# Hybrid transformer block: two gated feed-forwards around forgetting attention and pooling

A Trainium2 kernel in Tile, and a series of changes to it. Each change is traced through the code, then its result is given.

The block keeps the residual `h` in SBUF with features on partitions and 272 tokens (16 meta tokens and 256 others) along each row, and runs a gated feed-forward, causal attention with a forget gate beside windowed pooling, an output projection and a second gated feed-forward. Most large matmul operands are split into a high and a low F32R part, and TensorE adds three products per tile in PSUM, while ScalarE and VectorE make the splits and evacuate the banks. The steps after the setup are queued in `items`, and `run` walks that list, issuing weight loads up to five ahead and splits two or three ahead of their use. The second feed-forward runs 2x2 block products with a seven-product scheme on some units, uses the eight `psq` slots, and turns `hs[d]` to put tokens on partitions before the down results are added. Pools with few slots per tag, together with tracked reads and writes, order the engines.

## The inputs

The reference program's inputs, by name, type and shape:

~~~text
x: float32 [1, 256, 2048]
meta_tokens: float32 [16, 2048]
ffn1_norm: float32 [1, 2048]
ffn1_w_gate: float32 [1, 2048, 5632]
ffn1_w_up: float32 [1, 2048, 5632]
ffn1_w_down: float32 [1, 5632, 2048]
mix_norm: float32 [1, 2048]
w_in: float32 [1, 2048, 4104]
b_forget: float32 [1, 8]
q_norm: float32 [1, 128]
k_norm: float32 [1, 128]
pool_w: float32 [1, 4, 256, 256]
pool_scale: float32 [1, 1024]
w_out: float32 [1, 2048, 2048]
ffn2_norm: float32 [1, 2048]
ffn2_w_gate: float32 [1, 2048, 5632]
ffn2_w_up: float32 [1, 2048, 5632]
ffn2_w_down: float32 [1, 5632, 2048]
~~~

## The kernel

This version passes the check below.

~~~python
from contextlib import ExitStack
import concourse.bass as bass
import concourse.tile as tile
from concourse import mybir
from concourse._compat import with_exitstack
from concourse.masks import make_causal_mask, make_identity
F32 = mybir.dt.float32
F32R = mybir.dt.float32r
BF16 = mybir.dt.bfloat16
AF = mybir.ActivationFunctionType
ALU = mybir.AluOpType
P = 128
D = 2048
ND = D // P
FF = 5632
NF = FF // P
META = 16
SEQ = 256
L = META + SEQ
NH = 8
EPS = 1e-6
HALF = 8
KHALVES = ((0, HALF), (HALF, ND))
THIRDS = ((0, 16), (16, 32), (32, 44))
WINDOWS = (2, 4, 8, 16)
G1, GM, G2, GQ, GK, PSC, BF = 0, 16, 32, 48, 49, 50, 58
NPAR = 64
GLO = 32
@with_exitstack
def hymba_block(ctx: ExitStack, tc: tile.TileContext, t, out: bass.AP):
    nc = tc.nc
    const = ctx.enter_context(tc.tile_pool(name="const", bufs=1))
    rawp = ctx.enter_context(tc.tile_pool(name="rawp", bufs=6))
    hip = ctx.enter_context(tc.tile_pool(name="hip", bufs=4))
    lop = ctx.enter_context(tc.tile_pool(name="lop", bufs=4))
    hsp = ctx.enter_context(tc.tile_pool(name="hsp", bufs=1, side="right"))
    first_x, first_g, first_t = (ctx.enter_context(ExitStack()) for _ in range(3))
    xp = first_x.enter_context(tc.tile_pool(name="xp", bufs=1, side="right"))
    gp = first_g.enter_context(tc.tile_pool(name="gp", bufs=1))
    tmp = first_t.enter_context(tc.tile_pool(name="tmp", bufs=2))
    tmp1 = first_t.enter_context(tc.tile_pool(name="tmp1", bufs=1))
    psa = first_t.enter_context(tc.tile_pool(name="psa", bufs=4, space=bass.MemoryType.PSUM))
    psb = first_t.enter_context(tc.tile_pool(name="psb", bufs=4, space=bass.MemoryType.PSUM))
    later_pools = {}
    def late_pool(key, **kw):
        later_pools[key] = ctx.enter_context(
            tc.tile_pool(name=key, reuse_waits="tile", **kw)
        )
    def ps_q(name):
        return later_pools["psq"].tile([P, 512], F32, tag="q", name=name)
    def ps_a(name):
        return ps_q(name) if "psq" in later_pools else psa.tile([P, 512], F32, tag="a", name=name)
    def ps_b(name):
        return ps_q(name) if "psq" in later_pools else psb.tile([P, 512], F32, tag="b", name=name)
    par = const.tile([P, NPAR], F32, tag="par", name="par")
    nc.sync.dma_start(out=par, in_=t["par"])
    zero = tmp.tile([P, L], F32, tag="ea", name="zero")
    nc.vector.memset(zero, 0.0)
    zero = zero.bitcast(BF16)
    warm = ps_a("warm")
    for _ in range(9):
        nc.tensor.matmul(warm, zero[:, :P], zero[:, :512], start=True, stop=True)
    ones = tmp.tile([P, L], F32, tag="eb", name="one")[:, :P]
    nc.vector.memset(ones, 1.0)
    onesr = const.tile([P, P], F32R, tag="onesr", name="onesr")
    nc.vector.tensor_copy(onesr, ones)
    ident = const.tile([P, P], F32, tag="ident", name="ident")
    make_identity(nc, ident)
    identb = const.tile([P, P], BF16, tag="identb", name="identb")
    make_identity(nc, identb)
    maskb = const.tile([P, P], BF16, tag="maskb", name="maskb")
    make_causal_mask(nc, maskb, mask_val=-1e30)
    nc.scalar.preload_act_table_set("natural_log_exp_and_others")
    hs = [hsp.tile([P, 4, L], F32, tag=f"h{q}", name=f"h{q}") for q in range(4)]
    h = [hs[k // 4][:, k % 4, :] for k in range(ND)]
    FIRST = ((0, 2), (2, 4), (4, 6), (6, 8), (8, 12), (12, 16))
    def load_h(k0, k1):
        nc.sync.dma_start(
            out=hs[k0 // 4][:, k0 % 4 : k0 % 4 + k1 - k0, :], in_=t["h0"][:, k0:k1, :]
        )
    def split(src, n, tag, scale=None, name=""):
        x = (xp if tag[0] == "x" else gp).tile([P, 2, L], F32R, tag=tag, name=name)[:, :, :n]
        hi, lo = x[:, 0, :], x[:, 1, :]
        if scale is None:
            nc.scalar.copy(hi, src)
            nc.vector.tensor_tensor(out=lo, in0=src, in1=hi.bitcast(F32), op=ALU.subtract)
        else:
            nc.scalar.activation(hi, src, AF.Copy, scale=scale)
            nc.vector.scalar_tensor_tensor(
                out=lo, in0=src, scalar=scale, in1=hi.bitcast(F32), op0=ALU.mult, op1=ALU.subtract
            )
        return x
    class Norm:
        def __init__(self, name, off):
            self.name, self.off, self.n, self.acc = name, off, L - off, None
            self.R = tmp1.tile([P, L], F32, tag="R", name=f"R_{name}")[:, : self.n]
        def add(self, i):
            sq = tmp.tile([P, L], F32, tag="sq", name=f"sq_{self.name}{i}")[:, : self.n]
            if self.acc is None:
                self.acc = tmp1.tile([P, L], F32, tag="acc", name=f"acc_{self.name}")[:, : self.n]
                nc.scalar.activation(self.acc, h[i][:, self.off :], AF.Square)
            else:
                nc.scalar.activation(sq, h[i][:, self.off :], AF.Square)
                nc.vector.tensor_add(self.acc, self.acc, sq)
        def finish(self):
            ps = ps_b(f"ps_{self.name}")[:, : self.n]
            nc.tensor.matmul(ps, onesr.bitcast(F32), self.acc, start=True, stop=True)
            v = tmp1.tile([P, L], F32, tag="nv", name=f"v_{self.name}")[:, : self.n]
            nc.vector.tensor_scalar(v, ps, 1.0 / D, EPS, op0=ALU.mult, op1=ALU.add)
            rsqrt(self.R, v, self.n, self.name)
    def rsqrt(out_, v, n, name):
        y = tmp1.tile([P, 2 * L], F32, tag="ry", name=f"ry_{name}")[:, :n]
        s = tmp1.tile([P, 2 * L], F32, tag="rs", name=f"rs_{name}")[:, :n]
        nc.scalar.activation(y, v, AF.Ln)
        nc.scalar.activation(y, y, AF.Exp, scale=-0.5)
        nc.vector.tensor_mul(s, y, y)
        nc.vector.scalar_tensor_tensor(out=s, in0=s, scalar=-0.5, in1=v, op0=ALU.mult, op1=ALU.mult)
        nc.vector.scalar_tensor_tensor(out=out_, in0=s, scalar=1.5, in1=y, op0=ALU.add, op1=ALU.mult)
    items = []
    def W(src, nk, fn, split=None, ahead=2):
        items.append(("w", src, nk, fn, split or split_w, ahead))
    def C(fn):
        items.append(("c", None, 0, fn, None, 0))
    def mm3(ps, whl, x, k, first, last, apart=True):
        wh, wl = whl[0][:, k, :], whl[1][:, k, :]
        n = x.shape[-1]
        if n != SEQ or not apart:
            nc.tensor.matmul(ps[:, :n], wh, x[:, 0, :], start=first, stop=False)
            nc.tensor.matmul(ps[:, :n], wh, x[:, 1, :], start=False, stop=False)
            nc.tensor.matmul(ps[:, :n], wl, x[:, 0, :], start=False, stop=last)
            return
        if last:
            nc.tensor.matmul(ps[:, SEQ:], wl, x[:, 0, :], start=False, stop=False)
        nc.tensor.matmul(
            ps.rearrange("p (a n) -> p a n", a=2), wh, x, start=first, stop=last
        )
        if not last:
            nc.tensor.matmul(ps[:, SEQ:], wl, x[:, 0, :], start=False, stop=False)
    def halves(ps, n, apart):
        return [ps[:, :SEQ], ps[:, SEQ:]] if apart else [ps[:, :n]]
    def total(ps, n, name):
        if n != SEQ:
            return ps[:, :n]
        s = tmp.tile([P, L], F32, tag="pw", name=name)[:, :SEQ]
        nc.vector.tensor_reduce(
            out=s, in_=ps.rearrange("p (a n) -> p n a", a=2), axis=mybir.AxisListType.X, op=ALU.add
        )
        return s
    def split_w(raw, name):
        nk = raw.shape[1]
        hi = hip.tile([P, HALF, P], F32R, tag="hi", name=f"hi{name}")[:, :nk, :]
        nc.scalar.copy(hi, raw)
        lo = lop.tile([P, HALF, P], F32R, tag="lo", name=f"lo{name}")[:, :nk, :]
        nc.vector.tensor_tensor(out=lo, in0=raw, in1=hi.bitcast(F32), op=ALU.subtract)
        return hi, lo
    def split_gates(raw, name):
        hi = hip.tile([P, HALF, P], F32R, tag="hi", name=f"hi{name}")
        nc.scalar.copy(hi, raw)
        src, dst = raw[:, :, GLO : GLO + NH], hi[:, :, GLO : GLO + NH]
        nc.vector.tensor_tensor(out=dst, in0=src, in1=dst.bitcast(F32), op=ALU.subtract)
        return hi, None
    def run(items):
        DMA_AHEAD = 5
        ws = [i for i, it in enumerate(items) if it[0] == "w"]
        loads, count = [], 0
        for i in ws:
            count += items[i][1] is not None
            loads.append(count)
        raws, splits = {}, {}
        st = {"d": 0, "s": 0}
        def do_dma():
            n = st["d"]
            _, src, nk, _, _, _ = items[ws[n]]
            if n % 4 == 0 and n < 4 * len(FIRST):
                load_h(*FIRST[n // 4])
            if src is not None:
                raw = rawp.tile([P, HALF, P], F32, tag="raw", name=f"raw{n}")[:, :nk, :]
                nc.sync.dma_start(out=raw, in_=src)
                raws[n] = raw
            st["d"] += 1
        def do_split():
            n = st["s"]
            splits[n] = items[ws[n]][4](raws.pop(n, None), n)
            st["s"] += 1
        n = 0
        for kind, _, _, fn, _, ahead in items:
            while st["d"] < len(ws) and loads[st["d"]] - loads[n] <= DMA_AHEAD:
                do_dma()
            if kind == "c":
                fn()
                continue
            while st["s"] < min(n + 1 + ahead, len(ws)):
                do_split()
            fn(splits.pop(n))
            n = min(n + 1, len(ws) - 1)
    def ffn(name, wgu, wd, x, norm, off, after, first=()):
        T = L - off
        g = {}
        def gate_up(js, pieces, before):
            pss = {}
            def start():
                for j in js:
                    pss[j, 0], pss[j, 1] = ps_a(f"{name}g{j}"), ps_b(f"{name}u{j}")
            C(start)
            for k0, k1 in pieces:
                C(lambda k0=k0, k1=k1: before(k0, k1))
                for j in js:
                    for w in range(2):
                        def mul(whl, j=j, w=w, k0=k0, k1=k1):
                            for k in range(k0, k1):
                                mm3(pss[j, w], whl, x[k], k - k0, k == 0, k == ND - 1)
                        hf = k0 // HALF
                        W(wgu[j, w, hf, :, k0 - hf * HALF : k1 - hf * HALF, :], k1 - k0, mul)
            def evac():
                for j in js:
                    a = tmp.tile([P, L], F32, tag="ea", name=f"{name}a{j}")[:, :T]
                    b = tmp.tile([P, L], F32, tag="eb", name=f"{name}b{j}")[:, :T]
                    nc.vector.tensor_mul(a, total(pss[j, 0], T, f"{name}ta{j}"), norm.R)
                    nc.scalar.activation(a, a, AF.Silu)
                    nc.vector.tensor_mul(b, total(pss[j, 1], T, f"{name}tb{j}"), norm.R)
                    nc.vector.tensor_mul(b, b, a)
                    g[j] = split(b, T, f"g{j % 16}", name=f"{name}s{j}")
            return evac
        def down(d, third):
            f0, f1 = THIRDS[third]
            pss = {}
            apart = T == SEQ and (third, d) != (len(THIRDS) - 1, ND - 1)
            for s in range(f0, f1, HALF):
                nk = min(HALF, f1 - s)
                def mul(whl, s=s, nk=nk):
                    if s == f0:
                        pss[0] = ps_a(f"{name}d{third}_{d}")
                    for k in range(s, s + nk):
                        mm3(pss[0], whl, g[k], k - s, k == f0, k == f1 - 1, apart)
                W(wd[s // HALF, d, :, :nk, :], nk, mul)
            def evac():
                for part in halves(pss[0], T, apart):
                    nc.vector.scalar_tensor_tensor(
                        out=h[d][:, off:], in0=part, scalar=0.5, in1=h[d][:, off:],
                        op0=ALU.mult, op1=ALU.add,
                    )
                if third == len(THIRDS) - 1:
                    after(d)
            C(evac)
        for third, (f0, f1) in enumerate(THIRDS):
            held = []
            j = f0
            while j < f1:
                if first and j == 0:
                    held.append(gate_up((0, 1), FIRST, first[0]))
                    held.append(gate_up((2,), KHALVES, first[1]))
                    j = 3
                else:
                    held.append(gate_up((j,), KHALVES, lambda k0, k1: None))
                    j += 1
                if len(held) > 1 or j == 1:
                    C(norm.finish)
                for evac in held:
                    C(evac)
                held = []
            for d in range(ND):
                down(d, third)
    x1 = {}
    norm1 = Norm("n1", 0)
    def prep1(k0, k1):
        for k in range(k0, k1):
            x1[k] = split(h[k], L, f"x{k}", scale=par[:, G1 + k : G1 + k + 1], name=f"x1_{k}")
    def add1(k0, k1):
        for k in range(k0, k1):
            norm1.add(k)
    x2 = {}
    nm = {}
    def after1(d):
        if d == 0:
            nm["mix"] = Norm("nm", 0)
        nm["mix"].add(d)
        x2[d] = split(h[d], L, f"x{d}", scale=par[:, GM + d : GM + d + 1], name=f"x2_{d}")
    ffn("f1", t["wgu1"], t["wd1"], x1, norm1, 0, after1, (prep1, add1))
    cu = {}
    heads = [dict() for _ in range(NH)]
    mix = {}
    def in_tile(j, evac, off=0):
        pss = {}
        for hf in range(2):
            def mul(whl, hf=hf):
                if hf == 0:
                    pss[0] = ps_a(f"z{j}")
                for k in range(HALF):
                    kk = hf * HALF + k
                    mm3(pss[0], whl, x2[kk][:, :, off:], k, kk == 0, kk == ND - 1)
            W(t["win"][j, hf], HALF, mul)
        C(lambda: evac(total(pss[0], L - off, f"zt{j}")))
    def gates_tile(evac):
        pss = {}
        for hf in range(2):
            def mul(whl, hf=hf):
                if hf == 0:
                    pss[0] = ps_a("zf")
                for k in range(HALF):
                    kk = hf * HALF + k
                    for part in range(2):
                        nc.tensor.matmul(
                            pss[0][:, :L], whl[0][:, k, :], x2[kk][:, part, :],
                            start=kk + part == 0, stop=kk == ND - 1 and part == 1,
                        )
            W(t["win"][32, hf], HALF, mul, split_gates)
        C(lambda: evac(pss[0][:, :L]))
    cu["k"] = tmp1.tile([P, 2, L], F32R, tag="cuk", name="cuk")
    v3s = [tmp1.tile([P, P], F32R, tag=f"v3_{i}", name=f"v3_{i}") for i in range(2)]
    p3 = tmp1.tile([P, SEQ], F32R, tag="p3", name="p3")
    def prepare():
        one = tmp.tile([P, L], F32, tag="sq", name="one2")
        nil = tmp.tile([P, L], F32, tag="sq", name="nil")
        nc.gpsimd.memset(one, 1.0)
        nc.gpsimd.memset(nil, 0.0)
        for pl in range(2):
            nc.scalar.copy(cu["k"][:, pl, :], one)
        for x in v3s + [p3]:
            nc.scalar.copy(x, nil[:, : x.shape[-1]])
    def st_cuq(hd):
        r = 32 * (hd % 4)
        q = gp.tile([P, 2, L], F32R, tag=f"g{NH + hd}", name=f"cuq{hd}")[:, 0, :SEQ]
        one = onesr.bitcast(F32)[:, :1]
        nc.scalar.activation(q, one.to_broadcast([P, SEQ]), AF.Copy, scale=0.0)
        nc.scalar.copy(q[r : r + 2, :], one[r : r + 2, :].to_broadcast([2, SEQ]))
        cu["q"][hd] = q
        for a, n in ((2, 0), (3, 1)):
            nc.gpsimd.dma_start(
                out=q[r + a : r + a + 1, :], in_=cu["c"][n][hd : hd + 1, META:]
            )
    def forget(ps):
        R = nm["mix"].R
        x, e, d, p = (
            tmp.tile([P, L], F32, tag=n, name=f"f_{n}")[:NH, :] for n in ("pz", "pz", "pm", "pm")
        )
        nc.scalar.copy(x, ps[GLO : GLO + NH, :])
        nc.vector.tensor_add(x, ps[:NH, :], x)
        nc.vector.tensor_mul(x, x, R[:NH, :])
        nc.vector.tensor_scalar_add(x, x, par[:NH, BF : BF + 1])
        nc.scalar.activation(e, x, AF.Abs)
        nc.scalar.activation(e, e, AF.Exp, scale=-1.0)
        nc.vector.tensor_scalar_add(d, e, 2.0)
        nc.vector.reciprocal(d, d)
        nc.vector.tensor_mul(e, e, d)
        nc.vector.tensor_mul(d, e, e)
        nc.vector.tensor_scalar_mul(p, d, 1.0 / 17)
        yield
        for c in (15, 13, 11, 9, 7, 5, 3):
            if c == 9:
                yield
            nc.vector.scalar_tensor_tensor(
                out=p, in0=p, scalar=1.0 / c, in1=d, op0=ALU.add, op1=ALU.mult
            )
        nc.vector.scalar_tensor_tensor(out=p, in0=p, scalar=1.0, in1=e, op0=ALU.add, op1=ALU.mult)
        yield
        nc.vector.tensor_scalar_min(x, x, 0.0)
        nc.vector.scalar_tensor_tensor(out=x, in0=p, scalar=-2.0, in1=x, op0=ALU.mult, op1=ALU.add)
        nc.vector.memset(p, 1.0)
        nc.vector.tensor_tensor_scan(
            out=d, data0=p, data1=x, initial=0.0, op0=ALU.mult, op1=ALU.add
        )
        yield
        c = [
            pool.tile([P, L], F32R, tag=tag, name=f"c{n}")[:NH, :]
            for n, (pool, tag) in enumerate(((tmp1, "cq0"), (tmp1, "cq1"), (tmp, "pr"), (tmp, "sq")))
        ]
        nc.scalar.copy(c[0], d)
        nc.vector.tensor_tensor(out=c[1], in0=d, in1=c[0].bitcast(F32), op=ALU.subtract)
        nc.scalar.activation(c[2], d, AF.Copy, scale=-1.0)
        nc.vector.scalar_tensor_tensor(
            out=c[3], in0=d, scalar=-1.0, in1=c[2].bitcast(F32), op0=ALU.mult, op1=ALU.subtract
        )
        for pl in range(2):
            for r, n in ((0, 2), (1, 3)):
                nc.gpsimd.dma_start(out=cu["k"][r:P:32, pl, :], in_=c[n][4 * pl : 4 * pl + 4, :])
        cu["c"], cu["q"] = c, {}
    M3 = 3 * META
    def thrice(src, tag, lo, name):
        x = tmp.tile([P, 2, M3], F32R, tag=tag, name=name)[:, : src.shape[1], :]
        hi = [i for i in range(3) if i != lo]
        for i in hi:
            nc.scalar.copy(x[:, :, i * META : (i + 1) * META], src)
        nc.vector.tensor_tensor(
            out=x[:, :, lo * META : (lo + 1) * META], in0=src,
            in1=x[:, :, hi[0] * META : (hi[0] + 1) * META].bitcast(F32), op=ALU.subtract,
        )
        return x
    def evac_kqv(hd, what):
        def f(ps):
            H = heads[hd]
            R = nm["mix"].R
            o = META if what == "q" else 0
            z = tmp.tile([P, L], F32, tag=f"z{what}", name=f"z{what}{hd}")[:, o:]
            nc.vector.tensor_mul(z, ps, R[:, o:])
            H[what] = z
            if what == "v":
                H["vm"] = thrice(z[:, None, :META], "vm", 1, f"vm{hd}")
            else:
                if "sq" not in H:
                    H["sq"] = tmp1.tile([P, 2 * L], F32, tag="nvkq", name=f"sqkq{hd}")
                part = slice(0, L) if what == "k" else slice(L, L + SEQ)
                nc.scalar.activation(H["sq"][:, part], z, AF.Square)
        return f
    gqs = const.tile([P, 1], F32, tag="gqs", name="gqs")
    nc.vector.tensor_scalar_mul(gqs, par[:, GQ : GQ + 1], 1.0 / (P ** 0.5))
    def st_sq(hd):
        H = heads[hd]
        n = L + SEQ
        sq = H["sq"][:, :n]
        sh, sl = (tmp1.tile([P, 2 * L], F32R, tag=f"sq{w}", name=f"sq{w}{hd}")[:, :n] for w in "hl")
        nc.scalar.copy(sh, sq)
        nc.vector.tensor_tensor(out=sl, in0=sq, in1=sh.bitcast(F32), op=ALU.subtract)
        H["sq"] = sh, sl
    def st_norm(hd):
        H = heads[hd]
        n = L + SEQ
        sh, sl = H["sq"]
        v = tmp1.tile([P, 2 * L], F32, tag="nvkq", name=f"nvkq{hd}")[:, :n]
        for part in (slice(0, L), slice(L, n)):
            m = part.stop - part.start
            ps = ps_b(f"nkq{hd}_{part.start}")[:, :m]
            nc.tensor.matmul(ps, onesr, sh[:, part], start=True, stop=False)
            nc.tensor.matmul(ps, onesr, sl[:, part], start=False, stop=True)
            nc.vector.tensor_scalar(v[:, part], ps, 1.0 / P, EPS, op0=ALU.mult, op1=ALU.add)
        r = tmp1.tile([P, 2 * L], F32, tag="rkq", name=f"rkq{hd}")[:, :n]
        rsqrt(r, v, n, f"kq{hd}")
        for what, part, g in (("k", slice(0, L), par[:, GK : GK + 1]), ("q", slice(L, n), gqs)):
            nc.vector.scalar_tensor_tensor(
                out=H[what], in0=H[what], scalar=g, in1=r[:, part], op0=ALU.mult, op1=ALU.mult
            )
            H[what] = pair(tmp1, H[what], f"{what}s", f"{what}s{hd}")
    def pair(pool, src, tag, name):
        x = pool.tile([P, 2, src.shape[-1]], F32R, tag=tag, name=name)
        nc.scalar.copy(x[:, 0, :], src)
        nc.vector.tensor_tensor(
            out=x[:, 1, :], in0=src, in1=x[:, 0, :].bitcast(F32), op=ALU.subtract
        )
        return x
    HILO = ((0, 0), (0, 1), (1, 0))
    KB = ((0, META), (META, P + META), (P + META, L))
    def st_vt(hd):
        H = heads[hd]
        v = H["v"]
        vm = H["vm"]
        ps = ps_b(f"vt{hd}")
        for b in range(2):
            nc.tensor.transpose(ps[:, b * P : b * P + P], v[:, META + b * P : META + (b + 1) * P], ident)
        nc.tensor.transpose(ps[:M3, 2 * P : 3 * P], vm[:, 0, :].bitcast(F32), ident)
        v3 = v3s[hd % 2]
        vt1 = tmp.tile([P, P], F32, tag="vt1", name=f"vt1{hd}")
        vt0 = pair(tmp, ps[:, :P], "vt0", f"vt0{hd}")
        nc.scalar.copy(vt1, ps[:, P : 2 * P])
        nc.scalar.copy(v3[:M3, :], ps[:M3, 2 * P : 3 * P])
        H["vt"] = vt0, vt1, v3
    QB = ((0, P, P + META, 0), (P, 2 * P, L, P + META))
    SW = P + META + L
    def st_qk(hd):
        H = heads[hd]
        ps = ps_b(f"s{hd}")
        for q0, q1, nk, s0 in QB:
            o = ps[:, s0 : s0 + nk]
            for n, (a, b) in enumerate(HILO):
                nc.tensor.matmul(
                    o, H["q"][:, a, q0:q1], H["k"][:, b, :nk], start=n == 0, stop=False
                )
            nc.tensor.matmul(
                o, cu["q"][hd][:, q0:q1], cu["k"][:, hd // 4, :nk], start=False, stop=False
            )
            nc.tensor.matmul(o[:, nk - P :], identb, maskb, start=False, stop=True)
        pr = tmp.tile([P, SW], F32, tag="pr", name=f"pr{hd}")
        st = tmp.tile([P, 8], F32, tag="st", name=f"st{hd}")
        for b, (q0, q1, nk, s0) in enumerate(QB):
            o = ps[:, s0 : s0 + nk]
            mx, sm = st[:, b : b + 1], st[:, 2 + b : 3 + b]
            nc.vector.tensor_reduce(out=mx, in_=o, axis=mybir.AxisListType.X, op=ALU.max, negate=True)
            nc.scalar.activation(pr[:, s0 : s0 + nk], o, AF.Exp, bias=mx, accum_out=sm)
        nc.vector.reciprocal(st[:, 4:6], st[:, 2:4])
        for b, (q0, q1, nk, s0) in enumerate(QB):
            nc.vector.tensor_scalar_mul(
                pr[:, s0 : s0 + nk], pr[:, s0 : s0 + nk], st[:, 4 + b : 5 + b]
            )
        H["pr"] = pr
        blocks = pr[:, : 2 * QB[1][3]].rearrange("p (b k) -> p b k", b=2)
        H["pm"] = thrice(blocks[:, :, :META], "pmeta", 2, f"pmeta{hd}")
    def st_pt(hd):
        H = heads[hd]
        pr = H["pr"]
        ps1, ps0 = ps_b(f"pt1_{hd}"), ps_b(f"pt0_{hd}")
        a, b = QB[0][3], QB[1][3]
        pm = H["pm"]
        for q in range(2):
            nc.tensor.transpose(ps0[:M3, q * P : (q + 1) * P], pm[:, q, :].bitcast(F32), ident)
        nc.tensor.transpose(ps1[:, 0:P], pr[:, a + META : a + META + P], ident)
        nc.tensor.transpose(ps1[:, P : 2 * P], pr[:, b + META : b + META + P], ident)
        nc.tensor.transpose(ps1[:, 2 * P : 3 * P], pr[:, b + META + P : b + L], ident)
        pt1 = tmp1.tile([P, P], F32, tag="pt1", name=f"pt1_{hd}")
        nc.scalar.copy(p3[:M3, :], ps0[:M3, : 2 * P])
        pt0 = pair(tmp1, ps1[:, : 2 * P], "pt0", f"pt0_{hd}")
        nc.vector.tensor_copy(pt1, ps1[:, 2 * P : 3 * P])
        H["pt"] = pt0, pt1
    def st_pv(hd):
        H = heads[hd]
        pt0, pt1 = H["pt"]
        vt0, vt1, v3 = H["vt"]
        ps = ps_b(f"o{hd}")[:, :SEQ]
        nc.tensor.matmul(ps, v3, p3, start=True, stop=False)
        for a, b in HILO:
            nc.tensor.matmul(ps, vt0[:, a, :P], pt0[:, b, :], start=False, stop=False)
        nc.tensor.matmul(ps[:, P:], vt1, pt1, start=False, stop=True)
        mix[NH + hd] = split(ps, SEQ, f"g{NH + hd}", name=f"mix{NH + hd}")
    pooled = {}
    def evac_pool(c):
        def f(ps):
            R = nm["mix"].R
            w = WINDOWS[c // 2]
            off = META - w
            n = L - off
            p0 = tmp.tile([P, L], F32, tag="pz", name=f"pz{c}")[:, :n]
            nc.vector.tensor_mul(p0, ps, R[:, off:])
            s, step = p0, 1
            while step < w:
                s2 = tmp.tile([P, L], F32, tag="pw", name=f"pw{c}_{step}")[:, :n]
                a = 2 * step - 1
                nc.vector.tensor_add(s2[:, a:], s[:, a:], s[:, a - step : n - step])
                s, step = s2, 2 * step
            m = tmp.tile([P, SEQ], F32, tag="pm", name=f"pm{c}")
            nc.vector.scalar_tensor_tensor(
                out=m, in0=s[:, w:], scalar=1.0 / w, in1=p0[:, w:], op0=ALU.mult, op1=ALU.subtract
            )
            pooled[c] = split(m, SEQ, f"pl{c % 4}", name=f"pl{c}")
        return f
    def pool_mix(half):
        def mul(whl):
            for gi in range(2):
                gr = 2 * half + gi
                for dt in range(2):
                    ps = ps_b(f"pmx{gr}_{dt}")
                    for ct in range(2):
                        mm3(ps, whl, pooled[2 * gr + ct], gi * 4 + ct * 2 + dt, ct == 0, ct == 1, apart=False)
                    d = 2 * gr + dt
                    mix[d] = split(ps[:, :SEQ], SEQ, f"g{d}", scale=par[:, PSC + d : PSC + d + 1], name=f"mix{d}")
        return mul
    at = {}
    def later(slot, fn, *a):
        at.setdefault(slot, []).append(lambda: fn(*a))
    for hd in range(NH):
        b = 3 * hd + 2
        late = b + (hd == 0)
        later(b - 1, st_sq, hd)
        later(b, st_norm, hd)
        later(max(3, b - 1), st_cuq, hd)
        later(b + 2, st_vt, hd)
        later(late + 2, st_qk, hd)
        later(late + 4, st_pt, hd)
        later(late + 5, st_pv, hd)
    def gates_evac(ps):
        nm["mix"].finish()
        cu["steps"] = forget(ps)
        next(cu["steps"])
    gates_tile(gates_evac)
    order = []
    for hd in range(NH):
        order += [(16 + hd, evac_kqv(hd, "k")), (8 + hd, evac_kqv(hd, "q")), (24 + hd, evac_kqv(hd, "v"))]
    order += [(c, evac_pool(c)) for c in range(6)]
    tail = [(c, evac_pool(c)) for c in (6, 7)]
    def first_token(j):
        return META - WINDOWS[j // 2] if j < 8 else META if j < 16 else 0
    for n, (j, ev) in enumerate(order):
        in_tile(j, ev, first_token(j))
        if n == 1:
            C(prepare)
        if n < 4:
            C(lambda: next(cu["steps"], None))
        for fn in at.get(n, ()):
            C(fn)
    W(t["pw"][0], HALF, pool_mix(0))
    for j, ev in tail:
        in_tile(j, ev, first_token(j))
    for s in sorted(at):
        if s >= len(order):
            for fn in at[s]:
                C(fn)
    def kinds(n):
        return ["S" if i in (2, 4, 6) and i < n - 1 else "P" for i in range(n)]
    def operands(src, kind, base, ext, name):
        m = 4 if kind == "S" else 2
        b = base.rearrange("p s (a n) -> p s a n", a=4)
        nc.scalar.copy(b[:, 0], src)
        nc.vector.tensor_tensor(out=b[:, 1], in0=src, in1=b[:, 0].bitcast(F32), op=ALU.subtract)
        s = later_pools["x3p"].tile([P, 4, P], F32, tag="t2", name=f"s{name}")[:, :m, :]
        if kind == "S":
            nc.vector.tensor_sub(s[:, :2], src[:, :2], src[:, 1:4:2])
            nc.vector.tensor_sub(s[:, 2], src[:, 0], s[:, 1])
            nc.vector.tensor_sub(s[:, 3], src[:, 2], s[:, 2])
        else:
            nc.vector.tensor_sub(s, src[:, 0:4:2], src[:, 1:4:2])
        nc.scalar.copy(ext[:, 0], s)
        nc.vector.tensor_tensor(out=ext[:, 1], in0=s, in1=ext[:, 0].bitcast(F32), op=ALU.subtract)
    class Side:
        def __init__(self, pool, key, n):
            self.pool, self.key, self.kinds = pool, key, kinds(n)
            self.base, self.ext = {}, {}
        def alloc(self, u, name):
            pool = later_pools[self.pool]
            m = 4 if self.kinds[u] == "S" else 2
            self.base[u] = pool.tile([P, 2, 4 * P], F32R, tag=f"{self.key}b{u}", name=f"{name}b{u}")
            self.ext[u] = pool.tile([P, 2, m, P], F32R, tag=f"{self.key}e{u}", name=f"{name}e{u}")
        def block(self, u, which):
            where = {"A11": 0, "A21": 1, "A12": 2, "A22": 3}
            if which in where:
                x = self.base[u].rearrange("p s (a n) -> p s a n", a=4)[:, :, where[which]]
            else:
                x = self.ext[u][:, :, {"W3": 0, "W1": 1, "W2": 2, "W4": 3, "D1": 0, "D2": 1}[which]]
            return x[:, 0], x[:, 1]
    wps = {}
    def swap():
        first_x.close()
        first_t.close()
        late_pool("x3p", bufs=1, side="right")
        late_pool("psq", bufs=8, space=bass.MemoryType.PSUM)
    C(swap)
    side3 = Side("x3p", "x", ND // 2)
    def out_half(d, hf):
        def mul(whl):
            if hf == 0:
                wps[d] = ps_a(f"wo{d}")
            for k in range(HALF):
                src = mix[NH + k] if hf == 0 else mix[k]
                mm3(wps[d], whl, src, k, hf == 0 and k == 0, hf == 1 and k == HALF - 1)
        W(t["wout"][d, hf], HALF, mul)
    f2n = {}
    def out_evac(d):
        def f():
            x3p = later_pools["x3p"]
            for part in halves(wps[d], SEQ, True):
                nc.vector.tensor_add(h[d][:, META:], part, h[d][:, META:])
            if d == 0:
                f2n["acc"] = x3p.tile([P, SEQ], F32, tag="acc2", name="acc_n2")
                nc.scalar.activation(f2n["acc"], h[d][:, META:], AF.Square)
            else:
                sq = x3p.tile([P, SEQ], F32, tag="sq2", name=f"sq_n2{d}")
                nc.scalar.activation(sq, h[d][:, META:], AF.Square)
                nc.vector.tensor_add(f2n["acc"], f2n["acc"], sq)
            u = d // 2
            if d % 2 == 0:
                f2n["a"] = x3p.tile([P, 4, P], F32, tag="t1", name=f"a3_{u}")
                side3.alloc(u, "x3")
            nc.scalar.activation(
                f2n["a"][:, d % 2 * 2 : d % 2 * 2 + 2, :].rearrange("p a n -> p (a n)"),
                h[d][:, META:], AF.Copy, scale=par[:, G2 + d : G2 + d + 1],
            )
            if d % 2 == 1:
                operands(f2n["a"], side3.kinds[u], side3.base[u], side3.ext[u], f"3_{u}")
        C(f)
    out_half(0, 0)
    W(t["pw"][1], HALF, pool_mix(1))
    out_half(1, 0)
    out_half(0, 1)
    out_evac(0)
    out_half(1, 1)
    out_evac(1)
    for d in range(2, ND):
        out_half(d, 0)
        out_half(d, 1)
        out_evac(d)
    def swap2():
        first_g.close()
        late_pool("f2", bufs=1)
    C(swap2)
    NB = 512
    rt = const.tile([P, 8], F32, tag="rt", name="rt")
    def finish2():
        f2 = later_pools["f2"]
        v, y, s = (f2.tile([P, 2], F32, tag=f"n{i}", name=f"n2_{i}") for i in range(3))
        for i in range(2):
            ps = ps_q(f"ps_n2{i}")[:, :2]
            nc.tensor.matmul(
                ps, f2n["acc"][:, i * P : (i + 1) * P], onesr.bitcast(F32)[:, :2], start=True, stop=True
            )
            nc.vector.tensor_scalar(v[:, i : i + 1], ps[:, :1], 1.0 / D, EPS, op0=ALU.mult, op1=ALU.add)
        nc.scalar.activation(y, v, AF.Ln)
        nc.scalar.activation(y, y, AF.Exp, scale=-0.5)
        nc.vector.tensor_mul(s, y, y)
        nc.vector.scalar_tensor_tensor(out=s, in0=s, scalar=-0.5, in1=v, op0=ALU.mult, op1=ALU.mult)
        nc.vector.scalar_tensor_tensor(out=rt[:, :2], in0=s, scalar=1.5, in1=y, op0=ALU.add, op1=ALU.mult)
        nc.vector.tensor_scalar_mul(rt[:, 2:4], rt[:, :2], 0.5)
    PLAN = {"P": ((2, "A11", 0, 0), (4, "A21", 0, 0), (5, "A21", 0, 1), (3, "D1", 0, 1),
                  (2, "A12", 1, 0), (4, "A22", 1, 0), (5, "A22", 1, 1), (3, "D2", 1, 1)),
            "S": ((1, "A11", 0, 0), (2, "A12", 1, 0), (3, "W4", 1, 1), (5, "W1", 2, 0),
                  (7, "W3", 2, 1), (6, "W2", 3, 0), (4, "A22", 3, 1))}
    def halfcols(x):
        return x.rearrange("p a n -> p (a n)").rearrange("p (m c) -> p m c", m=2)
    def group(name, side, src, evac, between):
        Q = {}
        units = side.kinds
        seq = [(u, n) for u, kd in enumerate(units) for n in range(len(PLAN[kd]))]
        ends = {}
        for u, n in seq:
            q = PLAN[units[u]][n][0]
            ends.setdefault(q, [(u, n), None])[1] = (u, n)
        def product(u, n, hl):
            q, a, _, m = PLAN[units[u]][n]
            first, last = (ends[q][i] == (u, n) for i in range(2))
            if first:
                Q[q] = ps_q(f"{name}q{q}")
            ah, al = side.block(u, a)
            bh, bl = (x[:, m, :] for x in hl)
            nc.tensor.matmul(Q[q], ah, bh, start=first, stop=False)
            nc.tensor.matmul(Q[q], ah, bl, start=False, stop=False)
            nc.tensor.matmul(Q[q], al, bh, start=False, stop=last)
            if last and q in evac:
                evac[q](Q)
        for u, kd in enumerate(units):
            raw = {}
            def first_block(r, n, raw=raw):
                raw[0] = halfcols(r)
                hi, lo = (
                    later_pools["f2"].tile([P, 1, NB], F32R, tag=f"b{i}", name=f"{name}b{i}_{n}") for i in range(2)
                )
                nc.scalar.copy(hi[:, 0], raw[0][:, 0])
                nc.vector.tensor_tensor(
                    out=lo[:, 0], in0=raw[0][:, 0], in1=hi[:, 0].bitcast(F32), op=ALU.subtract
                )
                return hi, lo
            def sums(r, n, raw=raw, i=0):
                def tile_(k):
                    return later_pools["f2"].tile([P, HALF, P], F32, tag=f"T{k}", name=f"{name}T{k}_{n}")
                if i == 0:
                    raw[1] = halfcols(r)
                    raw["T0"] = tile_(0)
                    T = halfcols(raw["T0"])
                    nc.vector.tensor_add(T[:, 0], raw[0][:, 0], raw[0][:, 1])
                    nc.vector.tensor_add(T[:, 1], raw[0][:, 1], raw[1][:, 1])
                    return split_w(r, n)
                if i == 1:
                    raw["T1"] = tile_(1)
                    T = halfcols(raw["T1"])
                    nc.vector.tensor_add(T[:, 0], halfcols(raw["T0"])[:, 1], raw[0][:, 0])
                    nc.vector.tensor_add(T[:, 1], T[:, 0], raw[1][:, 0])
                    return split_w(raw["T0"], n)
                return split_w(raw["T1"], n)
            steps = range(2) if kd == "P" else range(4)
            for st in steps:
                def mul(whl, u=u, kd=kd, st=st):
                    hl = [x if x.shape[1] == 1 else halfcols(x) for x in whl]
                    for n, pr in enumerate(PLAN[kd]):
                        if pr[2] == st:
                            product(u, n, hl)
                split = None
                if kd == "S":
                    split = first_block if st == 0 else (
                        lambda r, n, f=sums, i=st - 1: f(r, n, i=i)
                    )
                W(src(u, st) if st < 2 else None, HALF, mul, split, ahead=3)
            for fn in between.get(u, ()):
                C(fn)
    def ht(d, i):
        return hs[d].rearrange("p a n -> p (a n)")[:, i * NB : (i + 1) * NB]
    def turn(d):
        def f():
            for i in range(2):
                ps = f2n[d, i] = ps_q(f"turn{d}_{i}")
                for k in range(4):
                    nc.tensor.transpose(
                        ps[:, k * P : (k + 1) * P], hs[d][:, k, META + i * P : META + (i + 1) * P], ident
                    )
            for i in range(2):
                nc.scalar.copy(ht(d, i), f2n[d, i])
        return f
    def f2t(shape, tag, name, pool="f2"):
        return later_pools[pool].tile(shape, F32, tag=tag, name=name)
    def gate_up_evac(j, store):
        E = {}
        def after1(Q):
            for i in range(2):
                store[i] = f2t([P, NB], f"a{i}", f"ga{j}_{i}")
            nc.scalar.copy(store[0], Q[1])
        def after6(Q):
            E["u"] = f2t([P, NB], "t1", f"gu{j}", "x3p")
            E["v"] = f2t([P, NB], "t2", f"gv{j}", "x3p")
            nc.vector.tensor_sub(E["u"], Q[6], store[0])
            nc.vector.tensor_sub(E["v"], E["u"], Q[7])
        def gate(i, a, b, op):
            nc.vector.tensor_tensor(out=store[i], in0=a, in1=b, op=op)
            nc.scalar.activation(store[i], store[i], AF.Silu, scale=rt[:, i : i + 1])
        def up(i, c):
            nc.vector.scalar_tensor_tensor(
                out=store[i], in0=c, scalar=rt[:, 2 + i : 3 + i], in1=store[i], op0=ALU.mult, op1=ALU.mult
            )
        def after2(Q):
            gate(0, Q[2], store[0], ALU.add)
        def after4(Q):
            gate(1, Q[4], E["v"], ALU.subtract)
        def after5(Q):
            nc.vector.tensor_add(E["v"], E["v"], Q[5])
            nc.vector.tensor_add(E["u"], E["u"], Q[5])
            up(1, E["v"])
        def after3(Q):
            nc.vector.tensor_add(E["u"], E["u"], Q[3])
            up(0, E["u"])
        return {1: after1, 6: after6, 2: after2, 4: after4, 5: after5, 3: after3}
    def down_evac(m, done):
        E = {}
        a, b = 2 * m, 2 * m + 1
        def add(d, i, x, op=ALU.add):
            nc.vector.tensor_tensor(out=ht(d, i), in0=ht(d, i), in1=x, op=op)
        def after1(Q):
            E["u"] = f2t([P, NB], "t2", f"du{m}", "x3p")
            nc.scalar.copy(E["u"], Q[1])
            add(a, 0, E["u"])
        def after6(Q):
            nc.vector.tensor_sub(E["u"], Q[6], E["u"])
            add(b, 0, E["u"])
            nc.vector.tensor_sub(E["u"], E["u"], Q[7])
            add(a, 1, E["u"], ALU.subtract)
            add(b, 1, E["u"])
        def after2(Q):
            add(a, 0, Q[2])
            done(a, 0)
        def after4(Q):
            add(a, 1, Q[4])
            done(a, 1)
        def after5(Q):
            add(b, 1, Q[5])
            done(b, 1)
            add(b, 0, Q[5])
        def after3(Q):
            add(b, 0, Q[3])
            done(b, 0)
        return {1: after1, 6: after6, 2: after2, 4: after4, 5: after5, 3: after3}
    def tokens_off(side, u, i, store):
        def f():
            ps = ps_q(f"gt{side.key}{u}")
            for k in range(2):
                for tk in range(2):
                    c = (2 * i + k) * P
                    nc.tensor.transpose(
                        ps[:, (2 * k + tk) * P : (2 * k + tk + 1) * P], store[tk][:, c : c + P], ident
                    )
            side.alloc(u, "g")
            a = f2t([P, 4, P], "t1", f"ga{u}", "x3p")
            nc.scalar.copy(a.rearrange("p a n -> p (a n)"), ps)
            operands(a, side.kinds[u], side.base[u], side.ext[u], f"g{u}")
        return f
    def f2_stage():
        waiting = []
        first = True
        j0 = 0
        for third, nj in enumerate((4, 4, 3)):
            side = Side("f2", "g", 2 * nj)
            for j in range(j0, j0 + nj):
                between = {}
                if first:
                    between[0] = [finish2]
                    first = False
                if j < 4:
                    between[1] = [turn(j)]
                for i, fn in enumerate(waiting):
                    between.setdefault(2 + i, []).append(fn)
                store = {}
                group(
                    f"f2_{j}", side3, lambda u, k, j=j: t["wgu2"][j, u, k],
                    gate_up_evac(j, store), between,
                )
                waiting = [tokens_off(side, 2 * (j - j0) + i, i, store) for i in range(2)]
            for m in range(2):
                between = {2 + i: [fn] for i, fn in enumerate(waiting)}
                waiting = []
                def done(d, i, third=third):
                    if third == 2:
                        nc.sync.dma_start(out=out[i, :, d * NB : (d + 1) * NB], in_=ht(d, i))
                group(
                    f"d2_{third}{m}", side, lambda u, k, m=m, j0=j0: t["wd2"][m, 2 * j0 + u, k],
                    down_evac(m, done), between,
                )
            j0 += nj
    f2_stage()
    run(items)
def _tiles(w):
    k, n = w.shape
    return w.reshape(k // P // HALF, HALF, P, n // P, P).transpose(3, 0, 2, 1, 4)
def kernel(**inputs):
    import numpy as np
    import concourse.bacc as bacc
    from concourse.bass_utils import run_bass_kernel_spmd
    f = {k: np.asarray(v) for k, v in inputs.items()}
    arrays = {}
    h0 = np.concatenate([f["meta_tokens"], f["x"][0]], axis=0)
    arrays["h0"] = h0.T.reshape(ND, P, L).transpose(1, 0, 2)
    gu = [_tiles(f[f"ffn1_w_{w}"][0]) for w in ("gate", "up")]
    arrays["wgu1"] = np.stack(gu, axis=1)
    wd = f["ffn1_w_down"][0]
    wd = np.concatenate([wd, np.zeros((4 * P, D), wd.dtype)], axis=0)
    arrays["wd1"] = wd.reshape(6, HALF, P, ND, P).transpose(0, 3, 2, 1, 4)
    gu = [f[f"ffn2_w_{w}"][0].reshape(ND // 2, 2, P, FF // 512, 512) for w in ("gate", "up")]
    arrays["wgu2"] = np.stack(gu, axis=4).transpose(3, 0, 1, 2, 4, 5).reshape(FF // 512, ND // 2, 2, P, HALF, P)
    wd = f["ffn2_w_down"][0].reshape(NF // 2, 2, P, 2, 1024)
    arrays["wd2"] = wd.transpose(3, 0, 1, 2, 4).reshape(2, NF // 2, 2, P, HALF, P)
    win = f["w_in"][0]
    wf, z = win[:, -NH:], np.zeros((D, GLO - NH), win.dtype)
    win = np.concatenate([win, z, wf, np.zeros((D, P - GLO - NH), win.dtype)], axis=1)
    arrays["win"] = _tiles(win)
    arrays["wout"] = _tiles(f["w_out"][0])[:, ::-1]
    pw = f["pool_w"][0].reshape(2, 2, 2, P, 2, P)
    arrays["pw"] = pw.transpose(0, 3, 1, 2, 4, 5).reshape(2, P, HALF, P)
    par = np.zeros((P, NPAR), np.float32)
    for c, n in ((G1, "ffn1_norm"), (GM, "mix_norm"), (G2, "ffn2_norm")):
        par[:, c : c + ND] = f[n][0].reshape(ND, P).T
    par[:, GQ] = f["q_norm"][0]
    par[:, GK] = f["k_norm"][0]
    par[:, PSC : PSC + 8] = f["pool_scale"][0].reshape(8, P).T
    par[:NH, BF] = f["b_forget"][0]
    arrays["par"] = par
    nc = bacc.Bacc("TRN2", target_bir_lowering=False, num_devices=1)
    ins, t = {}, {}
    for n, a in arrays.items():
        a = np.ascontiguousarray(a)
        ins[f"in_{n}"] = a
        t[n] = nc.dram_tensor(f"in_{n}", a.shape, F32, kind="ExternalInput").ap()
    out = nc.dram_tensor("out_0", (2, P, D), F32, kind="ExternalOutput").ap()
    with tile.TileContext(nc) as tc:
        hymba_block(tc, t, out)
    r = run_bass_kernel_spmd(nc, [ins], core_ids=[0])
    o = r.results[0]["out_0"]
    return np.ascontiguousarray(o.reshape(SEQ, D))[None]
~~~

## The check

Each version is built for the chip and then run in the instruction-level simulator with its race detector on. The run must end, and the outputs must be finite and agree with the reference within bounds. A version can fail by a data race (a PSUM bank conflict among them), a semaphore race, a deadlock, NaN or inf, wrong values, a read of memory that it has not written, or a refusal by the build. The simulator fills memory that was never written with NaN and refuses most reads of bytes that still belong to an earlier tile. Tile gives a tile its slot at its first write; tiles of one tag take their slots in the order in which the code first writes them, while other ready work may be reordered; a deadlock over slots is found when the kernel is built.

## Change 1, to the kernel above

~~~diff
--- before.py
+++ after.py
@@ -638,7 +638,7 @@
                 f2n["acc"] = x3p.tile([P, SEQ], F32, tag="acc2", name="acc_n2")
                 nc.scalar.activation(f2n["acc"], h[d][:, META:], AF.Square)
             else:
-                sq = x3p.tile([P, SEQ], F32, tag="sq2", name=f"sq_n2{d}")
+                sq = x3p.tile([P, SEQ], F32, tag="t2", name=f"sq_n2{d}")
                 nc.scalar.activation(sq, h[d][:, META:], AF.Square)
                 nc.vector.tensor_add(f2n["acc"], f2n["acc"], sq)
             u = d // 2
@@ -670,8 +670,8 @@
     NB = 512
     rt = const.tile([P, 8], F32, tag="rt", name="rt")
     def finish2():
-        f2 = later_pools["f2"]
-        v, y, s = (f2.tile([P, 2], F32, tag=f"n{i}", name=f"n2_{i}") for i in range(3))
+        n2 = later_pools["x3p"].tile([P, 6], F32, tag="t2", name="n2_t")
+        v, y, s = (n2[:, 2 * i : 2 * i + 2] for i in range(3))
         for i in range(2):
             ps = ps_q(f"ps_n2{i}")[:, :2]
             nc.tensor.matmul(
~~~

The change gives the `sq_n2{d}` squares the tag `t2` in `x3p` in place of `sq2`, and makes `finish2` cut `v`, `y` and `s` from one `t2` tile in place of three `f2` tiles. Two things are to be checked: whether each `sq_n2{d}` is last read before `operands` first writes its own `t2` tile, and whether `n2_t` is last read before `gate_up_evac` first writes `gv0`.

`t2` has one slot in `x3p`. Its largest tile, `[P, 4, P]` in F32, takes 2048 bytes per partition, and a square takes 1024. ScalarE writes `sq` by `AF.Square`, and its only reader is `nc.vector.tensor_add(f2n["acc"], f2n["acc"], sq)`. `operands` is called further down, at odd `d` only, and there `tensor_sub` first writes `s`. The first writes therefore run `sq_n21`, `s3_0`, `sq_n22`, `sq_n23`, `s3_1`, up to `sq_n215`, `s3_7`. The add needs no later `t2` tile, so each of the 15 squares frees the slot before its successor takes it. Each `s` is last read inside `operands`, by the subtract into `ext[:, 1]`, and frees the slot in the same way.

`finish2` sits in `between[0]` of group `f2_0`. `n2_t` takes 24 bytes, with `v`, `y` and `s` in columns 0:2, 2:4 and 4:6, each written in full before it is read. Its last reader is the `scalar_tensor_tensor` into `rt[:, :2]`; the closing `tensor_scalar_mul` reads only `rt`. `waiting` is empty in that group, so the next `t2` tile is `gv0`, first written by `after6` in unit 6. No two `t2` tiles are live together, and the values are unchanged.

Verdict: it passes the check.

Result: the version passed the check.

## Change 2, to the kernel above

~~~diff
--- before.py
+++ after.py
@@ -838,9 +838,9 @@
                         ps[:, (2 * k + tk) * P : (2 * k + tk + 1) * P], store[tk][:, c : c + P], ident
                     )
             side.alloc(u, "g")
-            a = f2t([P, 4, P], "t1", f"ga{u}", "x3p")
-            nc.scalar.copy(a.rearrange("p a n -> p (a n)"), ps)
-            operands(a, side.kinds[u], side.base[u], side.ext[u], f"g{u}")
+            operands(
+                ps.rearrange("p (a n) -> p a n", a=4), side.kinds[u], side.base[u], side.ext[u], f"g{u}"
+            )
         return f
     def f2_stage():
         waiting = []
@@ -853,8 +853,8 @@
                 if first:
                     between[0] = [finish2]
                     first = False
-                if j < 4:
-                    between[1] = [turn(j)]
+                elif j <= 4:
+                    between[1] = [turn(j - 1)]
                 for i, fn in enumerate(waiting):
                     between.setdefault(2 + i, []).append(fn)
                 store = {}
~~~

The change makes `tokens_off` pass its PSUM tile `ps` straight to `operands` without the copy to `a`, and moves each `turn` one group later. Two things are to be checked: whether each VectorE instruction in `operands` takes at most one tensor input from PSUM when `src` is `ps`, and whether `turn(3)` comes before `down_evac` first adds into `ht(3, i)`.

`ps` is a `ps_q` tile, so `src` lies in PSUM. In `operands`, `nc.scalar.copy(b[:, 0], src)` runs on ScalarE, and the subtract into `b[:, 1]` reads `src` from PSUM and `b[:, 0]` from SBUF, which is one PSUM input. The first call has `u` equal to 0, and `kinds(8)` makes unit 0 a `"P"`. The next VectorE line is then `nc.vector.tensor_sub(s, src[:, 0:4:2], src[:, 1:4:2])`, and both inputs are views of `ps`. The Trainium skill, in "PSUM — Partial Sum Buffer", allows a VectorE instruction one tensor input from PSUM; a chip would read the second as zeros. The build refuses the instruction.

`elif j <= 4` puts `turn(3)` into group `f2_4`, while `down_evac(1)` in `d2_01` adds into `ht(3, i)` before that group. This second fault would only spoil values when the kernel runs. The call of `operands` comes in `between[2]` of group `f2_1` as the instructions are being made, so the build stops there and nothing runs.

Verdict: the build refuses it.

Result: the version was refused by the build.

~~~text
AssertionError: tensor_tensor: in0 and in1 cannot both be in PSUM; an instruction reads at most one non-scalar input from PSUM (copy one to SBUF first)
  line 878, in hymba_block: run(items)
  line 190, in run: fn()
  line 841, in f: operands(
  line 596, in operands: nc.vector.tensor_sub(s, src[:, 0:4:2], src[:, 1:4:2])
~~~

## Change 3, to the kernel above

~~~diff
--- before.py
+++ after.py
@@ -771,16 +771,15 @@
         return later_pools[pool].tile(shape, F32, tag=tag, name=name)
     def gate_up_evac(j, store):
         E = {}
-        def after1(Q):
-            for i in range(2):
-                store[i] = f2t([P, NB], f"a{i}", f"ga{j}_{i}")
-            nc.scalar.copy(store[0], Q[1])
+        def after7(Q):
+            E["u"] = f2t([P, NB], "t1", f"gu{j}", "x3p")
+            E["v"] = f2t([P, 4, P], "t2", f"gv{j}", "x3p").rearrange("p a n -> p (a n)")
         def after6(Q):
-            E["u"] = f2t([P, NB], "t1", f"gu{j}", "x3p")
-            E["v"] = f2t([P, NB], "t2", f"gv{j}", "x3p")
-            nc.vector.tensor_sub(E["u"], Q[6], store[0])
+            after7(Q)
+            nc.vector.tensor_sub(E["u"], Q[6], Q[1])
             nc.vector.tensor_sub(E["v"], E["u"], Q[7])
-        def gate(i, a, b, op):
+        def gate(i, out, a, b, op):
+            store[i] = f2t([P, NB], f"a{i}", f"ga{j}_{i}")
             nc.vector.tensor_tensor(out=store[i], in0=a, in1=b, op=op)
             nc.scalar.activation(store[i], store[i], AF.Silu, scale=rt[:, i : i + 1])
         def up(i, c):
@@ -788,9 +787,9 @@
                 out=store[i], in0=c, scalar=rt[:, 2 + i : 3 + i], in1=store[i], op0=ALU.mult, op1=ALU.mult
             )
         def after2(Q):
-            gate(0, Q[2], store[0], ALU.add)
+            gate(0, None, Q[1], Q[2], ALU.add)
         def after4(Q):
-            gate(1, Q[4], E["v"], ALU.subtract)
+            gate(1, None, Q[4], E["v"], ALU.subtract)
         def after5(Q):
             nc.vector.tensor_add(E["v"], E["v"], Q[5])
             nc.vector.tensor_add(E["u"], E["u"], Q[5])
@@ -798,18 +797,16 @@
         def after3(Q):
             nc.vector.tensor_add(E["u"], E["u"], Q[3])
             up(0, E["u"])
-        return {1: after1, 6: after6, 2: after2, 4: after4, 5: after5, 3: after3}
+        return {6: after6, 2: after2, 4: after4, 5: after5, 3: after3}
     def down_evac(m, done):
         E = {}
         a, b = 2 * m, 2 * m + 1
         def add(d, i, x, op=ALU.add):
             nc.vector.tensor_tensor(out=ht(d, i), in0=ht(d, i), in1=x, op=op)
-        def after1(Q):
-            E["u"] = f2t([P, NB], "t2", f"du{m}", "x3p")
-            nc.scalar.copy(E["u"], Q[1])
-            add(a, 0, E["u"])
         def after6(Q):
-            nc.vector.tensor_sub(E["u"], Q[6], E["u"])
+            E["u"] = f2t([P, NB], "t1", f"du{m}", "x3p")
+            nc.vector.tensor_sub(E["u"], Q[6], Q[1])
+            add(a, 0, Q[1])
             add(b, 0, E["u"])
             nc.vector.tensor_sub(E["u"], E["u"], Q[7])
             add(a, 1, E["u"], ALU.subtract)
@@ -827,7 +824,7 @@
         def after3(Q):
             add(b, 0, Q[3])
             done(b, 0)
-        return {1: after1, 6: after6, 2: after2, 4: after4, 5: after5, 3: after3}
+        return {6: after6, 2: after2, 4: after4, 5: after5, 3: after3}
     def tokens_off(side, u, i, store):
         def f():
             ps = ps_q(f"gt{side.key}{u}")
@@ -838,9 +835,9 @@
                         ps[:, (2 * k + tk) * P : (2 * k + tk + 1) * P], store[tk][:, c : c + P], ident
                     )
             side.alloc(u, "g")
-            a = f2t([P, 4, P], "t1", f"ga{u}", "x3p")
-            nc.scalar.copy(a.rearrange("p a n -> p (a n)"), ps)
-            operands(a, side.kinds[u], side.base[u], side.ext[u], f"g{u}")
+            operands(
+                ps.rearrange("p (a n) -> p a n", a=4), side.kinds[u], side.base[u], side.ext[u], f"g{u}"
+            )
         return f
     def f2_stage():
         waiting = []
@@ -853,8 +850,8 @@
                 if first:
                     between[0] = [finish2]
                     first = False
-                if j < 4:
-                    between[1] = [turn(j)]
+                elif j <= 4:
+                    between[1] = [turn(j - 1)]
                 for i, fn in enumerate(waiting):
                     between.setdefault(2 + i, []).append(fn)
                 store = {}
~~~

The change drops both `after1` copies so that later steps read `Q[1]` from PSUM, passes `ps` straight to `operands`, and moves each `turn` one group later. Two things are to be checked: whether each VectorE instruction in `after6`, `gate` and `operands` takes at most one tensor input from PSUM, and whether `turn(3)` comes before `down_evac` first adds into `ht(3, i)`.

Every `Q[q]` is a `ps_q` tile in PSUM. In group `f2_0` the `"S"` units are 2, 4 and 6, so products 1, 7 and 6 close in unit 6, at steps 0, 2 and 3; products 2, 4, 5 and 3 close in unit 7. The returned dictionary has no entry for 1 or 7, so the first callback made is `after6`. After the two `f2t` tiles it issues `nc.vector.tensor_sub(E["u"], Q[6], Q[1])`, whose two tensor inputs are both PSUM tiles, since no SBUF copy of product 1 exists. VectorE takes at most one tensor input from PSUM, and the build refuses the instruction.

The same breach stands in `gate(0, None, Q[1], Q[2], ALU.add)`, which waits for unit 7, and in those `tensor_sub` lines of `operands` that read `src` twice, first called with `ps` in group `f2_1`. `turn(3)` moves to group `f2_4`, behind the adds into `ht(3, i)` in `d2_01`, which is a fault of values. All of these come after unit 6 of `f2_0`, where the build has already stopped.

Verdict: the build refuses it.

Result: the version was refused by the build.

~~~text
AssertionError: tensor_tensor: in0 and in1 cannot both be in PSUM; an instruction reads at most one non-scalar input from PSUM (copy one to SBUF first)
  line 194, in run: fn(splits.pop(n))
  line 748, in mul: product(u, n, hl)
  line 712, in product: evac[q](Q)
  line 779, in after6: nc.vector.tensor_sub(E["u"], Q[6], Q[1])
~~~

## Change 4, to the kernel above

~~~diff
--- before.py
+++ after.py
@@ -853,8 +853,8 @@
                 if first:
                     between[0] = [finish2]
                     first = False
-                if j < 4:
-                    between[1] = [turn(j)]
+                elif j <= 4:
+                    between[1] = [turn(j - 1)]
                 for i, fn in enumerate(waiting):
                     between.setdefault(2 + i, []).append(fn)
                 store = {}
~~~

The change moves each `turn` one gate-up group later, so that `turn(j - 1)` is placed in groups 1 to 4 in place of `turn(j)` in groups 0 to 3. Two things are to be checked: whether the two `ps_q` tiles of each `turn` find `psq` slots beside the group's open `Q` tiles, and whether every `turn(d)` comes before `down_evac` first adds into `ht(d, i)`.

`psq` has eight slots. A `between[1]` entry runs after unit 1; units 0 and 1 are `"P"` units, which open `Q` 2, 4, 5 and 3, and none of these closes before unit 7. The two tiles of `turn` make six. Their copies into `ht(d, i)` need only the transposes, so both slots come free again, and unit 2 then holds seven with one left for `tokens_off`. The first place holds.

`f2_stage` queues `f2_0` to `f2_3`, then `d2_00` and `d2_01`, and only then `f2_4`. `turn(j - 1)` puts `turn(0)` to `turn(2)` into `f2_1` to `f2_3`, but `turn(3)` into `f2_4`. In `d2_01`, `down_evac(1)` has `a, b = 2, 3` and adds results with tokens on partitions into `ht(3, i)`. At that point `hs[3]` still holds `h[12]` to `h[15]`, with features on partitions and 272 tokens per row. `turn(3)` then transposes this mixture, so the first third's down sums land on wrong tokens and features or in meta columns that `turn` drops, and output columns 1536 to 2047 are wrong.

Verdict: it gives wrong values.

Result: the version gave wrong values.

~~~text
output 0 (1, 256, 2048): relative error 3.960e-01 (under 2e-2 is asked for); farthest at (0, 145, 1586): -5.840339660644531 for 8.263821601867676
~~~
